# A change to a kernel

A Trainium2 kernel in Tile. Each change is traced through the code before it is run; then its result is given, and at the end why.

## The inputs

From the reference program:

~~~python
D_MODEL = 1024
BATCH = 1
SEQ = 512
DEPTH = 1
D_CONV = D_MODEL // 2
CONV_WIDTH = 31
M_INNER = D_MODEL // 2
M_HEADS = 4
M_HEAD_DIM = M_INNER // M_HEADS
QK_CONV_WIDTH = 4
CHUNK = 64
N_GROUPS = 4
E_PER_GROUP = 8
N_EXPERTS = N_GROUPS * E_PER_GROUP
TOP_K = 2
D_EXPERT = D_MODEL // 2
EXPERT_ROWS = 128
RMS_EPS = 1e-6
LN_EPS = 1e-5
IN_WIDTHS = (D_CONV, D_CONV, M_INNER, M_INNER, M_INNER, M_INNER, M_HEADS, M_HEADS, D_MODEL, D_MODEL)
D_IN = 2 * D_CONV + 4 * M_INNER + 2 * M_HEADS + 2 * D_MODEL
DEPTH_2 = 2
N_A_LAYERS = DEPTH_2 // 2
N_B_LAYERS = DEPTH_2 - N_A_LAYERS
A_HEADS = 8
A_DK = 128
A_DV = 128
A_CONV = 4
A_CHUNK = 64
A_QK = A_HEADS * A_DK
A_V = A_HEADS * A_DV
A_IN = 2 * A_QK + 2 * A_V + 2 * A_HEADS
B_HEADS = 16
B_KV_HEADS = 4
B_GROUP = B_HEADS // B_KV_HEADS
B_DH = 64
B_WINDOW = 128
B_BLOCK = 128
FFN_DIM = 2816
FFN_CONV = 3
EPS = 1e-6
_drawn_inputs = setup_inputs
def setup_inputs(seed=0):
    out = dict(first_inputs(seed))
    for name, value in second_inputs(seed + 1).items():
        if name != "x":
            out[name + "_2"] = value
    return out
def setup_inputs(seed=0):
    import zlib
    import numpy as np
    out = dict(_drawn_inputs(seed))
    spreads = {}
    factors = {'g_norm1': 6.671,
     'conv_dw_b': 5.256,
     'conv_ln_g': 8.0,
     'conv_ln_b': 6.669,
     'qk_conv_b': 7.338,
     'm_norm_g': 8.0,
     'g_norm2': 3.239,
     'b_rg': 8.0,
     'b_re': 8.0,
     'kv_norm_2': 3.631,
     'kv_b_2': 3.668,
     'b_norm_2': 6.147,
     'b_b_q_2': 8.0,
     'b_b_o_2': 9.834,
     'f_conv_b_2': 2.992,
     'b_sinks_2': 7.7}
    for name, (base, spread) in spreads.items():
        noise = np.random.default_rng([zlib.crc32(name.encode()), seed]).standard_normal(out[name].shape)
        drawn = base * np.exp(spread * noise) if base else spread * noise
        out[name] = __import__('jax').numpy.asarray(drawn.astype(out[name].dtype))
    for name, factor in factors.items():
        out[name] = (out[name] * factor).astype(out[name].dtype)
    return out
~~~

## The kernel

This version passes the check below. Parts that the changes do not touch are left out, as marked.

~~~python
from contextlib import ExitStack
import numpy as np
import concourse.bass as bass
import concourse.tile as tile
from concourse import mybir
from concourse.masks import make_identity
F32 = mybir.dt.float32
F32R = mybir.dt.float32r
I32 = mybir.dt.int32
U8 = mybir.dt.uint8
ACTF = mybir.ActivationFunctionType
ALU = mybir.AluOpType
AX = mybir.AxisListType
PSUM = bass.MemoryType.PSUM
DRAM = bass.MemoryType.DRAM
T = 512
NT = 4
D = 1024
KD = 8
EPS = 1e-6
class Net:
    def __init__(self, ctx, tc, a):
        self.ctx, self.tc, self.nc, self.a = ctx, tc, tc.nc, a
        self.pools = {}
        self.n = 0
    def pool(self, name, bufs=1, space=None, ctx=None):
        kw = {} if space is None else {"space": space}
        p = (ctx or self.ctx).enter_context(self.tc.tile_pool(name=name, bufs=bufs, **kw))
        self.pools[name] = p
        return p
    def tl(self, pool, tag, shape, dt=F32, bufs=None):
        self.n += 1
        kw = {} if bufs is None else {"bufs": bufs}
        return self.pools[pool].tile(shape, dt, tag=tag, name=f"{tag}_{self.n}", **kw)
    def act(self, dt=F32, shape=(128, T)):
        return self.tl("act", "act", list(shape), dt)
    def small(self, shape, dt=F32, tag="small"):
        n = 1
        for x in shape[1:]:
            n *= x
        if n >= 64:
            return self.act(dt, shape)
        return self.tl("small", f"{tag}{shape[1:]}{dt}", list(shape), dt)
    def const(self, name, shape, dt=F32):
        return self.pools["cst"].tile(list(shape), dt, name=name, tag=name)
    def setup(self, raw=5, w=3, res=10):
# ... lines 47 to 61 left out
        nc.vector.tensor_copy(out=z[32:40], in_=self.ident[32:40, 32:40])
        nc.scalar.copy(out=self.pick, in_=z)
    def res(self):
        return self.tl("res", "res", [128, T])
    def mm_ps(self):
        return self.tl("ps", "mm", [128, T], F32, bufs=3)
    def wk_ps(self):
        return self.tl("ps", "wk", [128, T], F32, bufs=self.n_wk)
    def raw(self, src, n):
        t = self.tl("raw", "raw", [128, 2048])
        self.nc.sync.dma_start(out=t[:, :n], in_=src)
        return t
    def split_w(self, src, n):
        hi = self.tl("w", "whi", [128, 1024], F32R)
        lo = self.tl("w", "wlo", [128, 1024], F32R)
        self.split(hi[:, :n], lo[:, :n], src)
        return hi, lo
    def split(self, hi, lo, src):
        self.nc.scalar.copy(out=hi, in_=src)
        self.nc.vector.tensor_tensor(out=lo, in0=src, in1=hi.bitcast(F32), op=ALU.subtract)
    def split_act(self, src, scale=None):
        hi, lo = self.act(F32R), self.act(F32R)
        if scale is None:
            self.split(hi, lo, src)
        else:
            self.nc.scalar.activation(out=hi, in_=src, func=ACTF.Copy, scale=scale)
            self.nc.vector.scalar_tensor_tensor(
                out=lo, in0=src, scalar=scale, in1=hi.bitcast(F32), op0=ALU.mult, op1=ALU.subtract)
        return hi, lo
    def dense(self, p, w, x, first=True, last=True, off=0):
        for _ in self.dense_steps(p, w, x, first, last, off):
            pass
    def dense_steps(self, p, w, x, first=True, last=True, off=0):
        wh, wl = w
        n = len(x)
        mm = self.nc.tensor.matmul
        for k, (xh, xl) in enumerate(x):
            s = slice(off + k * 128, off + (k + 1) * 128)
            mm(out=p, lhsT=wh[:, s], rhs=xh, start=first and k == 0, stop=False)
            yield
            mm(out=p, lhsT=wh[:, s], rhs=xl, start=False, stop=False)
            yield
            mm(out=p, lhsT=wl[:, s], rhs=xh, start=False, stop=last and k == n - 1)
            yield
    def rsqrt_cols(self, x, n, scale, eps):
        y = self.small([128, n], tag="rsqrt")
        for _ in self.rsqrt_steps(y, x, n, scale, eps):
            pass
        return y
# ... lines 111 to 131 left out
    def colsums(self, p, src, first=True, last=True, c0=0):
        for i in range(NT):
            self.nc.tensor.matmul(out=p[:, c0 + i:c0 + i + 1], lhsT=src[:, i * 128:(i + 1) * 128], rhs=self.ones,
                                  start=first and i == 0, stop=last and i == NT - 1)
    def sumsq(self, p, hs, gain=None, c0=0, first=True, last=True, direct=False):
        nc = self.nc
        acc = None
        for k, h in enumerate(hs):
            sq = self.act()
            nc.scalar.activation(out=sq, in_=h, func=ACTF.Square, scale=1.0 if gain is None else gain[:, k:k + 1])
            if direct:
                self.colsums(p, sq, first and k == 0, last and k == len(hs) - 1, c0)
            elif k == 0:
                acc = sq
            elif k < len(hs) - 1:
                nc.vector.tensor_tensor(out=acc, in0=acc, in1=sq, op=ALU.add)
            else:
                self.colsums(p, acc, first, False, c0)
                self.colsums(p, sq, False, last, c0)
    def bcast_cols(self, r):
        p = self.wk_ps()
        for i in range(NT):
            self.nc.tensor.matmul(out=p[:, i * 128:(i + 1) * 128], lhsT=r[:, i:i + 1].to_broadcast([128, 128]),
                                  rhs=self.ident, start=True, stop=True)
        return p
    def bcast_sb(self, r):
        pb = self.bcast_cols(r)
        rb = self.act()
        self.nc.scalar.copy(out=rb, in_=pb)
        return rb
    def rms(self, hs, eps=EPS, direct=False):
        p = self.wk_ps()
        self.sumsq(p, hs, direct=direct)
        r = self.rsqrt_cols(p[:, :NT], NT, 1.0 / D, eps)
        return r, self.bcast_sb(r)
    def narrow(self, src, n, x):
# ... lines 168 to 173 left out
        p = self.mm_ps()
        for k, (xh, xl) in enumerate(x):
            mm(out=p[:2 * n], lhsT=wc[:, k], rhs=xh, start=k == 0, stop=False)
            mm(out=p[:n], lhsT=wc[:, k, :n], rhs=xl, start=False, stop=k == KD - 1)
        t, f = self.act(), self.small([128, n])
        nc.scalar.copy(out=t[:2 * n], in_=p[:2 * n])
        nc.vector.tensor_tensor(out=f[:2 * n], in0=self.ident[:2 * n, :n], in1=self.ident[:2 * n, n:2 * n], op=ALU.add)
        o = self.wk_ps()
# ... lines 182 to 197 left out
    def ffn(self, hs, gain, w_up, taps, bias, w_down):
        nc = self.nc
        x = [self.split_act(hs[k], gain[:, k:k + 1]) for k in range(KD)]
        _, rb = self.rms(hs)
        NP = 22
        for half in range(2):
            av = []
            for i in range(half * 11, half * 11 + 11):
# ... lines 206 to 218 left out
                nc.vector.tensor_tensor(out=u, in0=g, in1=ys[1], op=ALU.mult)
                av.append(self.split_act(u))
            new = []
            for m in range(KD):
# ... lines 223 to 227 left out
                h = self.res()
                nc.vector.tensor_tensor(out=h, in0=p, in1=hs[m], op=ALU.add)
                new.append(h)
            hs = new
        return hs
def merge(*gens, fill=None):
    lists = [(g, n) for g, n in gens if g is not None]
    m = len(lists)
    if fill is not None:
        lists.append(fill)
    done = [0] * len(lists)
    alive = [True] * len(lists)
# ... lines 240 to 246 left out
class Delta:
    def delta_consts(self):
        nc = self.nc
        t, c, x, lo, up = (self.act(I32, (128, 128)) for _ in range(5))
        nc.gpsimd.iota(t, pattern=[[0, 128]], base=0, channel_multiplier=1)
        nc.gpsimd.iota(c, pattern=[[1, 128]], base=0, channel_multiplier=0)
        nc.vector.tensor_tensor(out=x, in0=t, in1=c, op=ALU.bitwise_xor)
        nc.vector.tensor_tensor(out=lo, in0=t, in1=c, op=ALU.is_gt)
        nc.vector.tensor_tensor(out=up, in0=c, in1=t, op=ALU.is_gt)
        self.masks = self.const("masks", [128, 14, 64], U8)
        for l in range(7):
            y = self.act(I32, (128, 128))
            nc.vector.tensor_scalar(out=y, in0=x, scalar1=l, scalar2=None, op0=ALU.logical_shift_right)
            for j, m in enumerate((lo, up)):
                b = lambda t: t.rearrange("p (g e c) -> p g e c", e=2, c=1 << l)[:, :, j, :]
                nc.vector.scalar_tensor_tensor(out=self.masks[:, 2 * l + j].rearrange("p (g c) -> p g c", c=1 << l),
                                               in0=b(y), scalar=1.0, in1=b(m), op0=ALU.is_equal, op1=ALU.mult)
    def rows(self, name, p, n):
        nc = self.nc
        t = self.pools["act"].tile([40, T], F32R, tag=name, name=name, bufs=1)
        nc.gpsimd.memset(t.bitcast(F32), 0.0)
        nc.scalar.copy(out=t[0:n], in_=p[0:n])
        nc.vector.tensor_tensor(out=t[32:32 + n], in0=p[0:n], in1=t[0:n].bitcast(F32), op=ALU.subtract)
        return t
    def row_bcast(self, p, rows, h):
        self.nc.tensor.matmul(out=p, lhsT=self.pick[:, h:h + 1].to_broadcast([40, 128]), rhs=rows, start=True, stop=True)
    def delta(self, x2, gf, x, sums, w_gate16, w_head, taps, dtB, alogB, onorm, w_out):
# ... lines 274 to 286 left out
        G = {}
# ... lines 288 to 312 left out
        d = self.small([128, NT, 8])
        nc.vector.tensor_tensor(out=d, in0=G["gl"], in1=G["gc"], op=ALU.subtract)
        nc.scalar.activation(out=G["egc"], in_=G["gc"], func=ACTF.Exp)
        nc.scalar.activation(out=G["egl"], in_=G["gl"], func=ACTF.Exp)
# ... lines 317 to 321 left out
        on = []
        fill = self.dl_gates(w_head, ot, on)
        pre = lambda h: self.dl_pre(st[h], h)
        merge((qkv(1), 3), (pre(0), 2))
        for s in range(9):
            merge((qkv(s + 2) if s < 6 else None, 3), (pre(s + 1) if s < 7 else None, 2),
                  (self.dl_inv(st[s]) if s < 8 else None, 8), (self.dl_scan(st[s - 1], s - 1, ot) if s else None, 5),
                  fill=(fill, 4) if s > 5 else None)
        new = []
        todo = []
        def finish():
            k, p, wp = todo.pop(0)
            self.dense(p, wp, on[7:], first=False, off=7 * 128)
            t, h = self.act(), self.res()
            nc.vector.scalar_tensor_tensor(out=t, in0=x2[k], scalar=gf[:, k:k + 1], in1=rb1, op0=ALU.mult, op1=ALU.mult)
            nc.vector.tensor_tensor(out=h, in0=p, in1=t, op=ALU.add)
            new.append(h)
        while len(on) < 7:
            next(fill)
        for k in range(KD):
            if k % 2 == 0:
# ... lines 343 to 346 left out
            if k == 2:
                for _ in fill:
                    pass
            if k > 1:
# ... lines 351 to 381 left out
    def dl_tile(self, w):
        nc = self.nc
        wp = self.split_w(w, 1024)
        p = self.mm_ps()
        self.dense(p, wp, self.dl_x)
        z = self.act()
        nc.vector.tensor_tensor(out=z, in0=p, in1=self.dl_rb, op=ALU.mult)
        return z
    def dl_proj(self, s, h, w_head, raws):
        nc = self.nc
        w = self.raw(w_head(h), 2048)
        for t, n in enumerate("qkv"):
            if n == "v":
                if h % 2 == 0:
# ... lines 396 to 406 left out
    def dl_gates(self, w_head, ot, on):
        nc = self.nc
        for h in range(8):
# ... lines 410 to 417 left out
            for n in range(NT):
                c = slice(n * 128, n * 128 + 128)
                nc.tensor.transpose(out=pt[:, c], in_=ot[h][:, c], identity=self.ident)
            o = self.act()
            nc.vector.scalar_tensor_tensor(out=o, in0=pt, scalar=self.dl_on, in1=g, op0=ALU.mult, op1=ALU.mult)
            on.append(self.split_act(o))
            yield
    def dl_pre(self, s, h):
# ... lines 426 to 430 left out
        p = self.wk_ps()
        for j, t in enumerate((s["q"], s["k"])):
            sq = self.act()
            nc.scalar.activation(out=sq, in_=t, func=ACTF.Square)
# ... lines 435 to 455 left out
        kT = self.act()
        nc.scalar.copy(out=kT, in_=pk2)
        yield
        pb = self.wk_ps()
        self.row_bcast(pb, self.gc_rows, h)
        dt = self.act()
        for n in range(NT):
            nc.vector.tensor_scalar(out=bl(dt, n), in0=bl(pb, n), scalar1=G["gc"][:, n, h:h + 1], scalar2=0.0,
                                    op0=ALU.subtract, op1=ALU.min)
        nc.scalar.activation(out=dt, in_=dt, func=ACTF.Exp)
        DT = self.act()
        nc.gpsimd.affine_select(out=b3(DT), in_=b3(dt), pattern=[[0, NT], [1, 128]], compare_op=ALU.is_ge, fill=0.0,
                                base=0, channel_multiplier=-1)
        eg = self.act()
# ... lines 470 to 472 left out
        s["qd"] = qd
        pv = self.wk_ps()
        for n in range(NT):
            nc.tensor.transpose(out=bl(pv, n), in_=bl(s["v"], n), identity=self.ident)
        vt = self.act()
        nc.scalar.copy(out=vt, in_=pv)
        s["vt"] = vt
        pG = self.wk_ps()
        for n in range(NT):
            mm(out=bl(pG, n), lhsT=bl(kT, n), rhs=bl(kT, n), start=True, stop=True)
        NTt = self.act()
        for n in range(NT):
            nc.vector.scalar_tensor_tensor(out=bl(NTt, n), in0=bl(pG, n), scalar=G["nbeta"][:, n, h:h + 1],
                                           in1=bl(DT, n), op0=ALU.mult, op1=ALU.mult)
        pA = self.wk_ps()
        for n in range(NT):
            mm(out=bl(pA, n), lhsT=bl(kT, n), rhs=bl(s["q"], n), start=True, stop=True)
        aT = self.act()
        nc.vector.tensor_tensor(out=aT, in0=pA, in1=DT, op=ALU.mult)
        s["aT"] = aT
        s["N"], s["kbe"] = NTt, kbe
        yield
    def dl_inv(self, s):
        nc = self.nc
        mm = nc.tensor.matmul
        b3 = lambda t: t.rearrange("p (n c) -> p n c", n=NT)
        bl = lambda t, n: t[:, n * 128:n * 128 + 128]
        NTt, kbe = s["N"], s["kbe"]
        Tm, Um, Y = self.act(), self.act(), self.act()
        for t in (Tm, Um):
            nc.gpsimd.tensor_copy(out=b3(t), in_=self.ident.unsqueeze(1).to_broadcast([128, NT, 128]))
        nc.gpsimd.memset(Y, 0.0)
        half = lambda t, l, j: t.rearrange("p (n g e c) -> p n g e c", n=NT, e=2, c=1 << l)[:, :, :, j, :]
        c4 = lambda p, l: p[:, :256].rearrange("p (n g c) -> p n g c", n=NT, c=1 << l)
        def put(t, l, j, p):
            m = self.masks[:, 2 * l + j].rearrange("p (g c) -> p g c", c=1 << l)
            nc.vector.copy_predicated(out=half(t, l, j), mask=m.unsqueeze(1).to_broadcast([128, NT, 64 >> l, 1 << l]),
                                      data=p)
        pY = self.wk_ps()
        for n in range(NT):
            nc.tensor.transpose(out=bl(pY, n), in_=bl(NTt, n), identity=self.ident)
        put(Tm, 0, 0, half(pY, 0, 0))
        put(Um, 0, 1, half(NTt, 0, 1))
        yield
        for l in range(1, 7):
            q = lambda p, n: p[:, n * 64:n * 64 + 64]
            pY = self.wk_ps()
            for n in range(NT):
                mm(out=q(pY, n), lhsT=bl(NTt, n), rhs=half(Tm, l, 0)[:, n], start=True, stop=True)
            nc.scalar.copy(out=half(Y, l, 0), in_=c4(pY, l))
            if l < 6:
                pT = self.wk_ps()
                for n in range(NT):
                    mm(out=q(pT, n), lhsT=bl(Um, n), rhs=half(Y, l, 0)[:, n], start=True, stop=True)
                put(Tm, l, 0, c4(pT, l))
                pU = self.wk_ps()
                for n in range(NT):
                    nc.tensor.transpose(out=bl(pU, n), in_=bl(Tm, n), identity=self.ident)
                put(Um, l, 1, half(pU, l, 1))
            else:
                pU = self.wk_ps()
                for n in range(NT):
                    mm(out=q(pU, n), lhsT=bl(Y, n), rhs=half(Um, l, 1)[:, n], start=True, stop=True)
                put(Um, l, 1, c4(pU, l))
            yield
        pc = self.wk_ps()
        for n in range(NT):
            mm(out=bl(pc, n), lhsT=bl(kbe, n), rhs=bl(Um, n), start=True, stop=True)
        kc = self.act()
        nc.scalar.copy(out=kc, in_=pc)
        s["kc"], s["U"] = kc, Um
        yield
    def dl_scan(self, s, h, ot):
        nc, G = self.nc, self.G
        mm = nc.tensor.matmul
        b3 = lambda t: t.rearrange("p (n c) -> p n c", n=NT)
        bl = lambda t, n: t[:, n * 128:n * 128 + 128]
        po = self.tl("ps", "po", [128, T], F32, bufs=1)
        S = None
        for n in range(NT):
            pv = self.wk_ps()
            mm(out=pv[:, :128], lhsT=bl(s["U"], n), rhs=bl(s["vt"], n), start=True, stop=n == 0)
            if n:
                mm(out=pv[:, :128], lhsT=bl(s["kc"], n), rhs=S, start=False, stop=True)
            vn = self.tl("small", "s128", [128, 128], F32, bufs=6)
            nc.vector.tensor_scalar(out=vn, in0=pv[:, :128], scalar1=G["beta"][:, n, h:h + 1], scalar2=None, op0=ALU.mult)
            if n:
                mm(out=bl(po, n), lhsT=bl(s["qd"], n), rhs=S, start=True, stop=False)
            mm(out=bl(po, n), lhsT=bl(s["aT"], n), rhs=vn, start=n == 0, stop=True)
            if n < NT - 1:
                pS = pv[:, 128:256]
                mm(out=pS, lhsT=bl(s["kd"], n), rhs=vn, start=True, stop=True)
                S2 = self.tl("small", "s128", [128, 128], F32, bufs=6)
                if n:
                    nc.vector.scalar_tensor_tensor(out=S2, in0=S, scalar=G["egl"][:, n, h:h + 1], in1=pS,
                                                   op0=ALU.mult, op1=ALU.add)
                else:
                    nc.vector.tensor_copy(out=S2, in_=pS)
                S = S2
            yield
        ss = self.small([128, NT])
        for n in range(NT):
            j = self.tl("small", "s128", [128, 128], F32, bufs=6)
            nc.scalar.activation(out=j, in_=bl(po, n), func=ACTF.Square, accum_out=ss[:, n:n + 1])
        t, t2 = self.small([128, NT]), self.small([128, NT])
        nc.vector.tensor_tensor(out=t, in0=ss, in1=s["rq"], op=ALU.mult)
        nc.vector.tensor_tensor(out=t2, in0=t, in1=s["rq"], op=ALU.mult)
        ro = self.rsqrt_cols(t2, NT, 1.0 / 128, EPS)
        f = self.small([128, NT])
        nc.vector.tensor_tensor(out=f, in0=ro, in1=s["rq"], op=ALU.mult)
        o = self.act()
        nc.vector.tensor_tensor(out=b3(o), in0=b3(po), in1=f.unsqueeze(2).to_broadcast([128, NT, 128]), op=ALU.mult)
        ot[h] = o
        yield
NB = 16
FILL = 12 * [(4, 4, 4)] + 3 * [(4, 4, 3)] + 4 * [(2, 2, 2)]
class Attn:
    def attn_consts(self):
        nc = self.nc
        d = self.const("distM", [128, 256])
        nc.gpsimd.iota(d, pattern=[[-1, 256]], base=128, channel_multiplier=1,
                       allow_small_or_imprecise_dtypes=True)
        nc.gpsimd.affine_select(out=d, in_=d, pattern=[[-1, 256]], compare_op=ALU.is_ge, fill=1e30,
                                base=128, channel_multiplier=1)
        nc.gpsimd.affine_select(out=d, in_=d, pattern=[[1, 256]], compare_op=ALU.is_ge, fill=1e30,
                                base=-1, channel_multiplier=-1)
        self.distM = d
        self.qscale = self.const("qscale", [128, KD])
        self.nslope = self.const("nslope", [128, 16])
        for h in range(16):
            slope = 2.0 ** (-(h + 1) / 2)
            nc.gpsimd.memset(self.nslope[:, h:h + 1], -slope)
            o = 64 * (h % 2)
            nc.gpsimd.memset(self.qscale[o:o + 64, h // 2:h // 2 + 1], 0.125 / slope)
    def attn(self, hs, g_kv, g_q, w_k, b_k, w_v, bvB, w_q, b_q, sinkB, w_o, b_o):
        nc = self.nc
        mm = nc.tensor.matmul
        x = [self.split_act(hs[k], g_kv[:, k:k + 1]) for k in range(KD)]
        r, rb = self.rms(hs)
        bq = self.small([128, KD])
        nc.vector.tensor_tensor(out=bq, in0=b_q, in1=self.qscale, op=ALU.mult)
        nsink = self.small([128, 16])
        nc.vector.tensor_scalar(out=nsink, in0=sinkB, scalar1=-1.0, scalar2=None, op0=ALU.mult)
        kk = [None] * 4
        w = self.raw(w_k, 2048)
        for j in range(2):
            wp = self.split_w(w[:, j * 1024:(j + 1) * 1024], 1024)
            p = self.mm_ps()
            self.dense(p, wp, x)
            z = self.act()
            nc.vector.tensor_tensor(out=z, in0=p, in1=rb, op=ALU.mult)
            nc.scalar.activation(out=z, in_=z, func=ACTF.Identity, bias=b_k[:, j:j + 1])
            for e in range(2):
                hi, lo = kk[2 * j + e] = self.act(F32R), self.act(F32R)
                f = slice(64 * e, 64 * e + 64)
                for o in (e, 1 - e):
                    nc.scalar.copy(out=hi[64 * o:64 * o + 64], in_=z[f])
                    nc.vector.tensor_tensor(out=lo[64 * o:64 * o + 64], in0=z[f], in1=hi[f].bitcast(F32), op=ALU.subtract)
        xq = [self.split_act(hs[k], g_q[:, k:k + 1]) for k in range(KD)]
        w = self.raw(w_v, 2048)
        wv = [self.split_w(w[:, j * 1024:(j + 1) * 1024], 1024) for j in range(2)]
        vt = []
        for i in range(NT):
            p = self.mm_ps()
            for k in range(KD):
                xh, xl = x[k]
                wh, wl = wv[k // 4]
                ws = slice((k % 4) * 256, (k % 4) * 256 + 256)
                ts = slice(i * 128, i * 128 + 128)
                mm(out=p[:, :256], lhsT=xh[:, ts], rhs=wh[:, ws], start=k == 0, stop=False)
                mm(out=p[:, :256], lhsT=xh[:, ts], rhs=wl[:, ws], start=False, stop=False)
                mm(out=p[:, :256], lhsT=xl[:, ts], rhs=wh[:, ws], start=False, stop=k == KD - 1)
            if i % 2 == 0:
                v2 = self.act()
            v = v2[:, (i % 2) * 256:(i % 2) * 256 + 256]
            nc.vector.scalar_tensor_tensor(out=v, in0=p[:, :256], scalar=r[:, i:i + 1], in1=bvB,
                                           op0=ALU.mult, op1=ALU.add)
            vt.append(v)
        qs, oT, new, held, raws = {}, [], [], {}, {}
        def weights(src, m):
            if m % 2 == 0:
                raws[0] = self.raw(src(m // 2), 2048)
            return self.split_w(raws[0][:, (m % 2) * 1024:(m % 2) * 1024 + 1024], 1024)
        def prep(kind, m):
            if kind < 2:
                return weights(w_q if kind == 0 else w_o, m)
        def turn(kind, m, wp):
            if kind == 0:
                p = self.mm_ps()
                yield from self.dense_steps(p, wp, xq)
                z = self.act()
                nc.vector.tensor_tensor(out=z, in0=p, in1=rb, op=ALU.mult)
                nc.scalar.activation(out=z, in_=z, func=ACTF.Identity, scale=self.qscale[:, m:m + 1], bias=bq[:, m:m + 1])
                for o in range(2):
                    q = qs[2 * m + o] = self.act(F32R)
                    h, l = (slice(64 * e, 64 * e + 64) for e in (o, 1 - o))
                    nc.scalar.copy(out=q[h], in_=z[h])
                    nc.vector.tensor_tensor(out=q[l], in0=z[h], in1=q[h].bitcast(F32), op=ALU.subtract)
            elif kind == 1:
                held[m] = self.mm_ps(), wp
                yield from self.dense_steps(held[m][0], wp, oT[:4], last=False)
            else:
                yield from self.dense_steps(*held[m], oT[4:6], first=False, last=False, off=512)
        def turns(units):
            w = prep(*units[0])
            for u, nxt in zip(units, units[1:] + [None]):
                w2 = prep(*nxt) if nxt else None
                yield from turn(*u, w)
                w = w2
        def fill(n):
            for _ in range(n):
                next(work, None)
        work = turns([(0, m) for m in range(KD)] + [(1, m) for m in range(3)] + [(2, m) for m in range(3)])
        with self.tc.manual_schedule(engines={mybir.EngineType.PE}):
            fill(49)
            st = {}
            for i in range(NB + 3):
                if i < NB:
                    g, n = divmod(i, NT)
                    if n == 0:
                        oT += [(self.act(F32R), self.act(F32R)) for _ in range(2)]
                    st[i] = dict(g=g, n=n)
                    self.attn_scores(st[i], [qs[4 * g + h] for h in range(4)], kk[g], nsink, sinkB)
                fill(FILL[i][0])
                if 0 <= i - 1 < NB:
                    self.attn_turn(st[i - 1])
                fill(FILL[i][1])
                if 0 <= i - 2 < NB:
                    self.attn_values(st[i - 2], vt)
                fill(FILL[i][2])
                if 0 <= i - 3:
                    self.attn_out(st.pop(i - 3), oT)
            for _ in work:
                pass
        for m in range(KD):
            if m in held:
                p, wp = held[m]
                self.dense(p, wp, oT[6:], first=False, off=768)
            else:
                wp = weights(w_o, m)
                p = self.mm_ps()
                self.dense(p, wp, oT)
            h = self.res()
            nc.vector.scalar_tensor_tensor(out=h, in0=p, scalar=b_o[:, m:m + 1], in1=hs[m], op0=ALU.add, op1=ALU.add)
            new.append(h)
        return new
    def attn_scores(self, s, qs, kk, nsink, sinkB):
        nc = self.nc
        g, n = s["g"], s["n"]
        nk = 256 if n else 128
        k0 = (n - 1) * 128 if n else 0
        dm = self.distM[:, 256 - nk:]
        qt = slice(n * 128, n * 128 + 128)
        mx = self.small([128, 4])
        ss = s["s"] = []
        col = [slice(j * 256, j * 256 + nk) for j in range(2)]
        ps = []
        for o in range(2):
            p = self.wk_ps()
            for j in range(2):
                for e in range(2):
                    nc.tensor.matmul(out=p[:, col[j]], lhsT=qs[2 * j + o][:, qt], rhs=kk[e][:, k0:k0 + nk],
                                     start=e == 0, stop=e == 1)
            ps.append(p)
        for o in range(2):
            t = self.act()
            for j in range(2):
                h = 2 * j + o
                nc.vector.tensor_tensor_reduce(out=t[:, col[j]], in0=ps[o][:, col[j]], in1=dm, scale=1.0, scalar=-3e38,
                                               op0=ALU.subtract, op1=ALU.max, accum_out=mx[:, h:h + 1])
            ss.append(t)
        hsl = slice(4 * g, 4 * g + 4)
        nm = self.small([128, 4])
        nc.vector.tensor_tensor(out=mx, in0=mx, in1=self.nslope[:, hsl], op=ALU.mult)
        nc.vector.tensor_tensor(out=nm, in0=mx, in1=nsink[:, hsl], op=ALU.min)
        es = self.small([128, 4])
        nc.vector.tensor_tensor(out=es, in0=nm, in1=sinkB[:, hsl], op=ALU.add)
        den = self.small([128, 4])
        for o in range(2):
            for j in range(2):
                h = 2 * j + o
                nc.scalar.activation(out=ss[o][:, col[j]], in_=ss[o][:, col[j]], func=ACTF.Exp,
                                     scale=2.0 ** (-(4 * g + h + 1) / 2), bias=nm[:, h:h + 1], accum_out=den[:, h:h + 1])
        nc.scalar.activation(out=es, in_=es, func=ACTF.Exp)
        nc.vector.tensor_tensor(out=den, in0=den, in1=es, op=ALU.add)
        s["rd"] = self.small([128, 4])
        nc.vector.reciprocal(out=s["rd"], in_=den)
    def attn_turn(self, s):
        nc = self.nc
        nb = 2 if s["n"] else 1
        pts = s["p"] = []
        for j in range(2):
            pt = self.wk_ps()
            t = self.act()
            for o in range(2):
                for b in range(nb):
                    c = slice(o * 256 + b * 128, o * 256 + b * 128 + 128)
                    nc.tensor.transpose(out=pt[:, c], in_=s["s"][j][:, c], identity=self.ident)
            v = lambda x: x if nb == 2 else x.rearrange("p (o k) -> p o k", o=2)[:, :, :128]
            if j == 0:
                nc.vector.tensor_copy(out=v(t), in_=v(pt))
            else:
                nc.scalar.copy(out=v(t), in_=v(pt))
            pts.append(t)
    def attn_values(self, s, vt):
        nc = self.nc
        g, n = s["g"], s["n"]
        nb = 2 if n else 1
        po = self.wk_ps()
        for hh in range(4):
            for b in range(nb):
                c = slice((hh // 2) * 256 + b * 128, (hh // 2) * 256 + b * 128 + 128)
                nc.tensor.matmul(out=po[:, hh * 64:hh * 64 + 64], lhsT=s["p"][hh % 2][:, c],
                                 rhs=vt[n - nb + 1 + b][:, g * 64:g * 64 + 64], start=b == 0, stop=b == nb - 1)
        s["o"] = self.act()
        nc.vector.tensor_tensor(out=s["o"][:, :256].rearrange("p (h d) -> p h d", h=4),
                                in0=po[:, :256].rearrange("p (h d) -> p h d", h=4),
                                in1=s["rd"].unsqueeze(2).to_broadcast([128, 4, 64]), op=ALU.mult)
    def attn_out(self, s, oT):
        n = s["n"]
        qt = slice(n * 128, n * 128 + 128)
        pq = self.wk_ps()
        for j in range(2):
            self.nc.tensor.transpose(out=pq[:, j * 128:j * 128 + 128], in_=s["o"][:, j * 128:j * 128 + 128],
                                     identity=self.ident)
        for j in range(2):
            hi, lo = oT[2 * s["g"] + j]
            self.split(hi[:, qt], lo[:, qt], pq[:, j * 128:j * 128 + 128])
def chain(*gens):
    for g in gens:
        yield from g
class Mixer:
    def ada_step(self, acc, w, cs, k):
        nc = self.nc
        if k == 0:
            nc.vector.tensor_scalar(out=acc, in0=w, scalar1=cs[:, k:k + 1], scalar2=None, op0=ALU.mult)
        else:
            nc.vector.scalar_tensor_tensor(out=acc, in0=w, scalar=cs[:, k:k + 1], in1=acc, op0=ALU.mult, op1=ALU.add)
    def ada_sum(self, accs):
        p = self.wk_ps()
        for j, t in enumerate(accs):
            self.nc.tensor.matmul(out=p[:, j:j + 1], lhsT=t, rhs=self.ones, start=True, stop=True)
        return p
    def ada_put(self, mod, p, b_ada, c, n):
        self.nc.vector.tensor_tensor(out=mod[:, c:c + n], in0=p[:, :n], in1=b_ada[:, c:c + n], op=ALU.add)
    def ada_part(self, w_ada, parts, cs, b_ada, mod):
        for i in parts:
            acc = self.tl("ada", "acc", [128, 1024], F32, 1)
            for k in range(KD):
                w = self.tl("ada", "ada", [128, 1024])
                self.nc.sync.dma_start(out=w, in_=w_ada(i, k // 2)[:, (k % 2) * 1024:(k % 2) * 1024 + 1024])
                self.ada_step(acc, w, cs, k)
                yield
            p = self.ada_sum([acc[:, j * 128:j * 128 + 128] for j in range(8)])
            self.ada_put(mod, p, b_ada, i * 8, 8)
            yield
# ... lines 829 to 869 left out
    def halved(self, name, t):
        o = self.const(name, t.shape)
        self.nc.vector.tensor_scalar(out=o, in0=t, scalar1=0.5, scalar2=None, op0=ALU.mult)
        return o
# ... lines 874 to 905 left out
    def conv_ln(self, ys, g, b, out):
# ... lines 907 to 915 left out
        for i in range(4):
            d = self.act()
            nc.vector.tensor_tensor(out=d, in0=ys[i], in1=mb, op=ALU.subtract)
            ds.append(d)
        self.sumsq(p, ds)
        r = self.rsqrt_cols(p[:, :NT], NT, 1.0 / 512, 1e-5)
        rb = self.bcast_cols(r)
        for i in range(4):
# ... lines 924 to 926 left out
            nc.scalar.activation(out=s, in_=n, func=ACTF.Silu, scale=g[:, i:i + 1], bias=b[:, i:i + 1])
            out.append(self.split_act(s))
            yield
    def ml_gates(self, w8, x, bifB):
# ... lines 931 to 955 left out
        ur, M = self.act(), self.act()[0:4]
        nc.scalar.copy(out=ur[0:4], in_=pr[0:4])
        nc.vector.tensor_tensor_scan(out=M, data0=ur[0:4], data1=ur[0:4], initial=0.0, op0=ALU.max, op1=ALU.max)
        pm = self.wk_ps()
# ... lines 960 to 962 left out
        d = self.small([128, 16])
        nc.vector.tensor_tensor(out=d, in0=f2(nb), in1=pm[:, :16], op=ALU.subtract)
        em = self.const("ml_em", [128, NT, 4])
        nc.scalar.activation(out=f2(em), in_=d, func=ACTF.Exp)
# ... lines 967 to 969 left out
    def ml_proj(self, s, h, w_kqv, x, taps, bias):
        nc = self.nc
        for j in range(2):
            n = 2 - j
            w = self.raw(w_kqv(h, j), n * 1024)
            for e in range(n):
# ... lines 976 to 978 left out
                z = self.act()
                nc.scalar.copy(out=z, in_=p)
                if j == 0:
                    c = (4 if e == 0 else 0) + h
# ... lines 983 to 986 left out
                else:
# ... lines 988 to 991 left out
                    v = self.act()
                    nc.scalar.copy(out=v, in_=pv)
                    s["v"] = v
                yield
    def ml_head(self, s, h, g, out):
# ... lines 997 to 1002 left out
        for n in range(NT):
# ... lines 1004 to 1008 left out
            nc.scalar.activation(out=e, in_=d, func=ACTF.Exp, scale=-1.0)
            nc.gpsimd.affine_select(out=bl(wt, n), in_=e, pattern=[[1, 128]], compare_op=ALU.is_ge, fill=0.0,
                                    base=0, channel_multiplier=-1)
            if n < 3:
# ... lines 1013 to 1016 left out
            P = self.act()
# ... lines 1018 to 1057 left out
    def sig_tiles(self, ws, x, n, out):
        nc = self.nc
        for i in range(n // 2):
            w = self.raw(ws(i), 2048)
            for e in range(2):
                wp = self.split_w(w[:, e * 1024:(e + 1) * 1024], 1024)
                p = self.mm_ps()
                self.dense(p, wp, x)
                s = self.act()
                nc.scalar.activation(out=s, in_=p, func=ACTF.Tanh, scale=0.5)
                out.append(s)
                yield
    def mixer(self, c):
# ... lines 1071 to 1077 left out
        SP, DVE = mybir.EngineType.SP, mybir.EngineType.DVE
        with self.tc.manual_schedule(engines={SP}):
# ... lines 1080 to 1086 left out
            for k in range(KD):
                h = self.act()
                nc.scalar.activation(out=h, in_=ts[k], func=ACTF.Identity, scale=g1[:, k:k + 1], bias=mod[:, k:k + 1])
                x.append(self.split_act(h))
            us = []
            merge((self.glu_conv(c["w_glu"], x, None, None, us), 4), (ada(2), 9))
# ... lines 1093 to 1099 left out
        head = [self.ml_head(st[h], h, mg, hm) for h in range(4)]
        merge((chain(*proj), 12), (ada(3), 9), fill=(conv, 9))
        dense = chain(self.sig_tiles(c["w_o"], x, 4, so), self.sig_tiles(c["w_ga"], x, 8, sga),
                      self.sig_tiles(c["w_gb"], x, 8, sgb))
        merge((conv, 19 * 1.25), (chain(*head), 20 * 1.25), (dense, 20))
        hs = []
        for h in range(4):
            t = self.act()
            nc.vector.scalar_tensor_tensor(out=t, in0=so[h], scalar=1.0, in1=hm[h], op0=ALU.add, op1=ALU.mult)
            hs.append(self.split_act(t))
        for _ in self.conv_ln(ys, c["ln_g"], c["ln_b"], ya):
            pass
        md = []
        late = ada(4, 5)
        for f in range(KD):
# ... lines 1115 to 1119 left out
            self.dense(pa, wp, ya)
            self.dense(pb, wp, hs, off=512)
            t1, t2, m = self.act(), self.act(), self.act()
            nc.vector.scalar_tensor_tensor(out=t1, in0=sga[f], scalar=1.0, in1=pa, op0=ALU.add, op1=ALU.mult)
            nc.vector.scalar_tensor_tensor(out=t2, in0=sgb[f], scalar=1.0, in1=pb, op0=ALU.add, op1=ALU.mult)
            nc.vector.tensor_tensor(out=m, in0=t1, in1=t2, op=ALU.add)
            md.append(self.split_act(m))
        gt = self.halved("gt_half", mod[:, 16:24])
        self.moe_pre(mod, c["g_norm2"], c["w_r"], c["b_r"])
# ... lines 1129 to 1146 left out
NE = 32
R = 84
GR = 3
BIG = 1024.0
FAR = 4096.0
class Moe:
    def moe_prep(self):
        nc = self.nc
        c = {}
        for name, n, pattern, base, ch in (("rev", NE, [[-1, NE]], NE, 0), ("slot", R, [[1, R]], -int(BIG), 0),
                                           ("tokv", NT, [[-256, NT]], int(FAR), -2)):
            c[name] = self.const(name, [128, n])
            nc.gpsimd.iota(c[name], pattern=pattern, base=base, channel_multiplier=ch, allow_small_or_imprecise_dtypes=True)
        self.rev, self.slot, self.tokv = c["rev"], c["slot"], c["tokv"]
        self.yd = self.pools["dram"].tile([2 * T, D], F32, name="yd")
        self.qd = self.pools["dram"].tile([128, NE * 8], F32, name="qd")
        self.od = self.pools["dram"].tile([128, 16], F32, name="od")
# ... lines 1164 to 1192 left out
    def moe_rows(self, x1, rb, hT):
        nc = self.nc
        hs = []
        def scaled(k):
            t, h = self.act(), self.act()
            nc.vector.tensor_tensor(out=t, in0=x1[k], in1=rb, op=ALU.mult)
            nc.scalar.activation(out=h, in_=t, func=ACTF.Identity, scale=self.gg2[:, k:k + 1], bias=self.sh2[:, k:k + 1])
            hs.append(h)
        for k in range(KD):
            scaled(k)
            if k % 2:
                yield
        for k in range(KD):
            p = self.wk_ps()
            for i in range(NT):
                nc.tensor.transpose(out=p[:, i * 128:i * 128 + 128], in_=hs[k][:, i * 128:i * 128 + 128],
                                    identity=self.ident)
            hT.append(self.split_act(p))
            yield
    def first_max(self, x, n, rev, m, o):
# ... lines 1213 to 1227 left out
    def router(self, r, out):
# ... lines 1229 to 1236 left out
        G, E = L[:, :, 0:4], L[:, :, 4:36]
# ... lines 1238 to 1254 left out
        OH, C = self.small([128, NT, NE]), self.small([128, NT + 1, NE])
# ... lines 1256 to 1267 left out
        ps = self.act()
        nc.scalar.copy(out=ps[:, :128 + NE], in_=pp[:, :128 + NE])
        pp3 = pp[:, :128].rearrange("p (n e) -> p n e", n=NT)
        self.qv = self.act(shape=[128, NE, 8])
# ... lines 1272 to 1275 left out
    def router_rest(self, G, gm, m0, m1, oh, pp):
# ... lines 1277 to 1279 left out
        se, pg, dm, ex, s1, rs = (self.small([128, NT], tag="wt") for _ in range(6))
        nc.vector.tensor_tensor(out=d, in0=G, in1=gm.unsqueeze(2).to_broadcast([128, NT, 4]), op=ALU.subtract)
        nc.scalar.activation(out=eg, in_=d, func=ACTF.Exp)
        nc.vector.tensor_reduce(out=se, in_=eg, axis=AX.X, op=ALU.add)
        nc.vector.reciprocal(out=pg, in_=se)
        wt = self.const("wtok", [128, NT, 2])
        nc.vector.tensor_tensor(out=dm, in0=m1, in1=m0, op=ALU.subtract)
        nc.scalar.activation(out=ex, in_=dm, func=ACTF.Exp)
        nc.vector.tensor_scalar(out=s1, in0=ex, scalar1=1.0, scalar2=None, op0=ALU.add)
# ... lines 1289 to 1292 left out
        V = []
# ... lines 1294 to 1330 left out
    def places(self, s, q):
        self.nc.vector.tensor_tensor(out=s, in0=self.slot.unsqueeze(1).to_broadcast([128, NT, R]),
                                     in1=q.unsqueeze(2).to_broadcast([128, NT, R]), op=ALU.is_equal)
    def ex_rows(self, hT, qs, xs):
        nc = self.nc
        n = len(qs)
        s = self.tl("y", "s", [128, NT, GR * R], F32R)
        for i, q in enumerate(qs):
            self.places(s[:, :, i * R:(i + 1) * R], q)
        for k in range(KD):
# ... lines 1341 to 1345 left out
            x = self.act(F32R)
            nc.scalar.copy(out=x[:, :2 * n * R], in_=p[:, :2 * n * R])
            for i in range(n):
                xs[i].append((x[:, i * R:(i + 1) * R], x[:, (n + i) * R:(n + i + 1) * R]))
            yield s
    def three(self, outs, l, w, first, last):
        (lh, ll), (wh, wl) = l, w
        for p, (x, y) in enumerate(((lh, wh), (lh, wl), (ll, wh))):
            for i, o in enumerate(outs):
                self.nc.tensor.matmul(out=o[:R], lhsT=x, rhs=y[:, i * T:(i + 1) * T], start=first and p == 0,
                                      stop=last and p == 2)
# ... lines 1357 to 1372 left out
    def ex_turn(self, a):
        nc = self.nc
        p = self.tl("ps", "xg", [128, T], F32, bufs=2)
        for k in range(4):
            nc.tensor.transpose(out=p[:, k * R:(k + 1) * R], in_=a[:R, k * 128:k * 128 + 128], identity=self.ident[:R, :R])
        ah, al = self.act(F32R), self.act(F32R)
        self.split(ah[:, :4 * R], al[:, :4 * R], p[:, :4 * R])
        return ah, al
    def ex_down(self, a, w_dn, rows):
# ... lines 1382 to 1391 left out
        for i in range(2):
            nc.scalar.copy(out=y[:R, i * T:(i + 1) * T], in_=ys[i][:R])
        nc.gpsimd.indirect_dma_start(out=self.yd, out_offset=bass.IndirectOffsetOnAxis(ap=rows, axis=0), in_=y[:R],
                                     in_offset=None, bounds_check=2 * T - 1, oob_is_err=False)
# ... lines 1396 to 1402 left out
        def side(q):
            nonlocal t
            next(rows, None)
            if q == 1 and a is not None:
                t = self.ex_turn(a)
# ... lines 1408 to 1421 left out
    def moe_more(self, hT, w_gu, w_dn):
# ... lines 1423 to 1425 left out
        with tc.For_i(0, n) as i:
# ... lines 1427 to 1429 left out
            nc.sync.dma_start(out=sh, in_=self.od[:, bass.ds(i, 1)])
            nc.vector.tensor_scalar(out=q, in0=qv[:, 0:4], scalar1=sh, scalar2=None, op0=ALU.subtract)
            x = [[]]
            for s in self.ex_rows(hT, [q], x):
# ... lines 1434 to 1441 left out
    def moe_combine(self, x1, mod, gf, gain):
# ... lines 1443 to 1457 left out
        def first(j):
            for i in range(NT):
                a, b = ys[j, i, 0], ys[j, i, 1]
                nc.scalar.activation(out=a, in_=a, func=ACTF.Copy, scale=self.wt[:, i, 0:1])
                nc.vector.scalar_tensor_tensor(out=b, in0=b, scalar=self.wt[:, i, 1:2], in1=a, op0=ALU.mult, op1=ALU.add)
        def second(k):
            p = self.mm_ps() if k % 2 else self.wk_ps()
            for i in range(NT):
                c = (k % 4) * 128
                nc.tensor.transpose(out=p[:, i * 128:i * 128 + 128], in_=ys[k // 4, i, 1][:, c:c + 128], identity=self.ident)
            t = self.res()
            nc.vector.scalar_tensor_tensor(out=t, in0=p, scalar=mod[:, 40 + k:41 + k], in1=x1[k], op0=ALU.mult,
                                           op1=ALU.add)
            x2.append(t)
        def third(k):
            x.append(self.split_act(x2[k], gg[:, k:k + 1]))
            sq = self.act()
            nc.scalar.activation(out=sq, in_=x2[k], func=ACTF.Square)
            for i in range(NT):
                nc.tensor.matmul(out=sums[:, 2 * i:2 * i + 2], lhsT=sq[:, i * 128:i * 128 + 128], rhs=g2[:, k],
                                 start=k + i == 0, stop=k == KD - 1 and i == NT - 1)
# ... lines 1479 to 1488 left out
    def two_norms(self, sums):
        nc = self.nc
        sv = sums[:, :8].rearrange("p (n c) -> p c n", c=2)
        v = self.small([128, 2, NT])
        t = self.small([128, NT])
        nc.vector.tensor_scalar(out=v[:, 0], in0=sv[:, 0], scalar1=1.0 / D, scalar2=EPS, op0=ALU.mult, op1=ALU.add)
        nc.vector.tensor_scalar(out=t, in0=v[:, 0], scalar1=EPS, scalar2=None, op0=ALU.mult)
        nc.vector.scalar_tensor_tensor(out=v[:, 1], in0=sv[:, 1], scalar=1.0 / D, in1=t, op0=ALU.mult, op1=ALU.add)
        rr = self.rsqrt_cols(v.rearrange("p c n -> p (c n)"), 8, 1.0, 0.0)
        return rr[:, 0:4], rr[:, 4:8]
VEC = [("c", 8), ("b_ada", 48), ("g_norm1", 8), ("g_norm2", 8), ("g_final", 8), ("dw_b", 4), ("ln_g", 4), ("ln_b", 4),
# ... lines 1500 to 1502 left out
ROW = [("b_if", 8), ("b_r", 36), ("dt", 8), ("alog", 8), ("sink", 16), ("b_v", 256)]
def views(t, spec):
    out, o = {}, 0
    for name, n in spec:
        out[name] = t[:, o:o + n]
        o += n
    return out
class Kernel(Net, Delta, Attn, Mixer, Moe):
    def run(self):
# ... lines 1512 to 1517 left out
        def load_consts():
            nc.sync.dma_start(out=vec[:, 64:], in_=a["vec"][:, 64:])
            nc.sync.dma_start(out=row, in_=a["row"].to_broadcast([128, nr]))
# ... lines 1521 to 1550 left out
        with ExitStack() as ph:
            self.pool("act", 50, ctx=ph)
            with ExitStack() as q:
                self.pool("ps", 1, PSUM, ctx=q)
                self.n_wk = 4
                x2, x, sums = self.moe_combine(x1, mod, c["g_final"], c["a_norm"])
                hs = self.delta(x2, c["g_final"], x, sums, a["a_g"], two("a_h"), c["a_w"], c["dt"],
                                c["alog"], c["a_onorm"], two("a_o"))
            with ExitStack() as q:
                self.pool("ps", 1, PSUM, ctx=q)
                self.n_wk = 5
                for l in range(2):
                    hs = self.ffn(hs, c["f_norm"][:, 8 * l:8 * l + 8], lambda i: a["f_up"][l, i],
                                  c["f_w"][:, 3 * l:3 * l + 3], c["f_b"][:, 44 * l:44 * l + 44],
                                  lambda s, m: a["f_dn"][l, s, m])
                    if l == 0:
                        hs = self.attn(hs, c["kv_norm"], c["b_norm"], a["b_k"][0], c["b_k"], a["b_v"], c["b_v"],
                                       two("b_q"), c["b_q"], c["sink"], two("b_o"), c["b_o"])
                p = self.wk_ps()
                self.sumsq(p, hs)
                rb = self.bcast_cols(self.rsqrt_cols(p[:, :NT], NT, 1.0 / D, EPS))
                for k in range(KD):
                    o = self.act()
                    nc.vector.scalar_tensor_tensor(out=o, in0=hs[k], scalar=c["final"][:, k:k + 1], in1=rb,
                                                   op0=ALU.mult, op1=ALU.mult)
                    nc.sync.dma_start(out=a["out"][k], in_=o)
# ... lines 1577 to 1579 left out
    def tiles(w):
        k, n = w.shape
        return w.reshape(k // 128, 128, n // 128, 128).transpose(2, 1, 0, 3).reshape(n // 128, 128, k)
    def pairs(t):
        return t.reshape(len(t) // 2, 2, 128, -1).transpose(0, 2, 1, 3).reshape(len(t) // 2, 128, -1)
# ... lines 1585 to 1621 left out
def kernel(**inputs):
# ... lines 1623 to 1626 left out
    for name, x in host_layout({k: np.asarray(v) for k, v in inputs.items()}).items():
        arrays[f"in_{name}_dram"] = x
        args[name] = nc.dram_tensor(f"in_{name}_dram", x.shape, mybir.dt.from_np(x.dtype), kind="ExternalInput").ap()
    args["out"] = nc.dram_tensor("out_0_dram", (KD, 128, T), F32, kind="ExternalOutput").ap()
# ... lines 1631 to 1635 left out
~~~

## The check

Each version is built for the chip and then run in the instruction-level simulator with its race detector on. The run must end, and the outputs must be finite and agree with the reference within bounds. A version can fail by a data race, a semaphore race, a deadlock, NaN or inf, wrong values, a read of memory that it has not written, or a refusal by the build. The simulator fills memory that was never written with NaN and refuses most reads of bytes that still belong to an earlier tile. Tile gives a tile its slot at its first write; tiles of one tag take their slots in the order in which the code first writes them, while other ready work may be reordered; a deadlock over slots is found when the kernel is built.

## Change 1, to the kernel above

~~~diff
--- before.py
+++ after.py
@@ -585,7 +585,7 @@
         ot[h] = o
         yield
 NB = 16
-FILL = 12 * [(4, 4, 4)] + 3 * [(4, 4, 3)] + 4 * [(2, 2, 2)]
+FILL = 12 * [(4, 4, 4)] + 3 * [(3, 3, 2)] + 4 * [(2, 2, 2)]
 class Attn:
     def attn_consts(self):
         nc = self.nc
@@ -613,7 +613,7 @@
         nc.vector.tensor_tensor(out=bq, in0=b_q, in1=self.qscale, op=ALU.mult)
         nsink = self.small([128, 16])
         nc.vector.tensor_scalar(out=nsink, in0=sinkB, scalar1=-1.0, scalar2=None, op0=ALU.mult)
-        kk = [None] * 4
+        kk, zk = [None] * 4, []
         w = self.raw(w_k, 2048)
         for j in range(2):
             wp = self.split_w(w[:, j * 1024:(j + 1) * 1024], 1024)
@@ -621,16 +621,11 @@
             self.dense(p, wp, x)
             z = self.act()
             nc.vector.tensor_tensor(out=z, in0=p, in1=rb, op=ALU.mult)
+            zk.append(z)
             nc.scalar.activation(out=z, in_=z, func=ACTF.Identity, bias=b_k[:, j:j + 1])
-            for e in range(2):
-                hi, lo = kk[2 * j + e] = self.act(F32R), self.act(F32R)
-                f = slice(64 * e, 64 * e + 64)
-                for o in (e, 1 - e):
-                    nc.scalar.copy(out=hi[64 * o:64 * o + 64], in_=z[f])
-                    nc.vector.tensor_tensor(out=lo[64 * o:64 * o + 64], in0=z[f], in1=hi[f].bitcast(F32), op=ALU.subtract)
-        xq = [self.split_act(hs[k], g_q[:, k:k + 1]) for k in range(KD)]
         w = self.raw(w_v, 2048)
         wv = [self.split_w(w[:, j * 1024:(j + 1) * 1024], 1024) for j in range(2)]
+        xq = []
         vt = []
         for i in range(NT):
             p = self.mm_ps()
@@ -648,6 +643,14 @@
             nc.vector.scalar_tensor_tensor(out=v, in0=p[:, :256], scalar=r[:, i:i + 1], in1=bvB,
                                            op0=ALU.mult, op1=ALU.add)
             vt.append(v)
+            xq += [self.split_act(hs[k], g_q[:, k:k + 1]) for k in (2 * i, 2 * i + 1)]
+        for j, z in enumerate(zk):
+            for e in range(2):
+                hi, lo = kk[2 * j + e] = self.act(F32R), self.act(F32R)
+                f = slice(64 * e, 64 * e + 64)
+                for o in (e, 1 - e):
+                    nc.scalar.copy(out=hi[64 * o:64 * o + 64], in_=z[f])
+                    nc.vector.tensor_tensor(out=lo[64 * o:64 * o + 64], in0=z[f], in1=hi[f].bitcast(F32), op=ALU.subtract)
         qs, oT, new, held, raws = {}, [], [], {}, {}
         def weights(src, m):
             if m % 2 == 0:
@@ -684,7 +687,7 @@
                 next(work, None)
         work = turns([(0, m) for m in range(KD)] + [(1, m) for m in range(3)] + [(2, m) for m in range(3)])
         with self.tc.manual_schedule(engines={mybir.EngineType.PE}):
-            fill(49)
+            fill(61)
             st = {}
             for i in range(NB + 3):
                 if i < NB:
~~~

### Trace

1. The hunks, in order.
- Hunk 1: `FILL` rows 12 to 14 go from (4,4,4-1) to (3,3,2); this alters how many steps of `work` fall between attention stages.
- Hunk 2: adds the list `zk`.
- Hunk 3: keeps both `z` tiles (tag "act") in `zk`, removes the `kk` split and the `xq` build, sets `xq = []`.
- Hunk 4: builds two `xq` pairs per trip of the V loop; the `kk` split follows that loop.
- Hunk 5: `fill(49)` becomes `fill(61)`.

2. Length of `work`. `dense_steps` yields three times per pair. Kind 0: 8 × 24 = 192. Kind 1: 3 × 12 = 36. Kind 2: 3 × 6 = 18. Total 246. Old: 49 + 144 + 33 + 24 = 250. New: 61 + 144 + 24 + 24 = 253. `next(work, None)` absorbs the excess.

3. Is `qs` filled in time? The tail of `turn(0, m)` runs on call 24(m+1)+1. `attn_scores` at i=4g needs m = 2g, 2g+1, so call 48g+49. The new count before trip i ≤ 12 is 61+12i: i=0 gives 61 ≥ 49, i=4 109 ≥ 97, i=8 157 ≥ 145, i=12 205 ≥ 193. Every key exists.

4. Does kind 1 read `oT[:4]` before it is written? Its first matmul is call 193. Old: count 193 is reached in the last fill of i=11 (181 → 193). New: before i=11 the count is 61+132 = 193, so call 193 is the last of `fill(FILL[10][2])`, calls 190 to 193. `oT[0:2]` is finished by `attn_out` of stage 3 at i=6. `oT[2:4]` is finished by stage 7, at the end of i=10, after that fill. Of the matmuls, call 193 issues only `mm(out=p, lhsT=wh[:, s], rhs=xh, start=first and k == 0` with k=0, reading `oT[0]`, complete since i=6. Pair k=2 is first read on call 199, inside i=11, after `self.attn_out(st.pop(7), oT)`. All four column blocks are written by then.

5. Kind 2 reads `oT[4:6]`, finished by stage 11 at the end of i=14. Its first matmul is call 229. New counts: 205 before i=12, then 213, 221, and 229 at the end of the fills of i=14. So call 229 is the last of `fill(FILL[14][2])`, and it precedes `self.attn_out(st.pop(i - 3), oT)` for stage 11. Old counts: 193, 204, 215, 226 at the end of i=14, so call 229 fell in i=15.

6. Is call 229 truly the first kind 2 matmul? Call c issues the c-th matmul: call 1 runs to the first `yield`, after matmul 1. Matmuls 1 to 192 are kind 0, consistent with call 193 running the tail of m=7, and with the constant 49 = 48+1. Matmuls 193 to 228 are kind 1. Matmul 229 is kind 2, m=0, k=0, `rhs=xh` with `xh = oT[4][0]`, all 512 columns. Recount: 61 + 12×12 = 205; 3 × (3+3+2) = 24; sum 229.

7. What does `oT[4][0]` hold then? It is allocated at i=8 (g=2). `self.split(hi[:, qt], lo[:, qt], ...)` writes columns 0:128 at i=11 (stage 8), 128:256 at i=12, 256:384 at i=13, 384:512 at i=14 (stage 11). Matmul 229 comes in program order before the last write. Tile tracks it as a read followed by a write, so the copy into columns 384:512 is ordered after the matmul. Those 128 columns of the slot were never written under this tile's name; the "act" pool of 50 slots has cycled many times, so they still belong to an earlier tile, and the simulator refuses that read.

8. Remaining places. `xq` keeps the order k = 0,1 / 2,3 / 4,5 / 6,7 and is complete before `fill(61)`. `zk[j]` gets its bias by the in-place activation before the moved split reads it. The `lo` write with o = 1−e reads `hi[f]`, written on the first pass o = e; both inputs start on the same partition.

9. Slots of "act" before the attention loop: `x` 16, `rb` 1, `zk` 2, `v2` 2, `xq` 16 give 37. `x` is released after the V loop, then `kk` takes 8. The peak is under 50. Inside the loop `qs` tiles come one trip earlier, a small growth; the full live count there is not formed here, so a slot deadlock is possible but not shown.

10. PSUM tag "mm", 3 slots: `held[0]` is first written on call 193, after the tail of m=7 reads its tile; three held tiles fill three slots, unchanged. Tag "whi" slot count is in `setup`, partly left out; the order of `prep` and `turn` is unchanged.

11. Weighing. Steps 5 to 7 give a fault on every schedule: matmul 229 reads `oT[4][0][:, 384:512]` before stage 11 writes it. A slot deadlock at build would come earlier but is only a possibility. The forecast is a refused read of bytes that belong to another tile.

Verdict before the run: it reads memory that it has not written, or goes out of bounds (chance of passing: 4 in 100).

### Result

The version read memory that it had not written, or went out of bounds.

~~~text
RuntimeError: Attempt to read data for sbuf tensor act_4175_17969 (id: 3396) accessed memory that's potentially conflicting with
  - act_3985_17174 (line 34, 
~~~

## Trying a fix

Step 7 found this: matmul 229 reads `oT[4][0]` before stage 11 fills it. The 190 between act_4175 and act_3985 is the creation distance from `xq[3][1]` to `oT[4][0]`. `FILL` rows 12 to 14 must total at most 23 calls.

~~~diff
--- before.py
+++ after.py
@@ -586,5 +586,5 @@
         yield
 NB = 16
-FILL = 12 * [(4, 4, 4)] + 3 * [(3, 3, 2)] + 4 * [(2, 2, 2)]
+FILL = 12 * [(4, 4, 4)] + 3 * [(3, 2, 2)] + 4 * [(2, 2, 2)]
 class Attn:
     def attn_consts(self):
~~~

The counts become 205, 212, 219 and 226, so matmul 229 falls in i=15, after `attn_out` of stage 11. The sum is 61 + 144 + 21 + 24 = 250, which covers the 246 steps. Calls up to 212 keep their places. The failing version got through the build, so a slot deadlock from this small delay is unlikely. A second fault in the moved `kk` or `xq` lines remains possible, but their reads check out. Chance of passing: 92 in 100.

The patched version passed the check.

The run confirms that holding the count at 226 until stage 11 is written closes the refused read, with no slot deadlock behind it; the patched version was not run on a chip. This cures the fault and gives up three filler calls across i=12 to 14. The forecast's "Calls up to 212 keep their places" is false: call 211 moves from the second fill of i=12 to the third, harmlessly.

## Why change 1 failed

Tile takes the dependencies in the order in which the code issues the accesses, so a read placed before the last write of its tile cannot wait for that write, under `manual_schedule` or without it.

In the original kernel the count after the fills of i=14 was 49 + 144 + 33 = 226, so call 229 fell in i=15, after `self.attn_out(st.pop(i - 3), oT)` for stage 11.

By the code, a chip would be harmed too (not run): stale columns would be added into `held[0]` for tokens 384 to 511.

The trace in hindsight. The forecast was right. Steps 5 to 7 decided it. Step 9 left a slot deadlock open; the program was built and simulated, so none arose. Steps 9 and 10 left the full "act" count and the "whi" slot count unformed, the latter resting on left-out `setup`. The patched version keeps the count of 193 before i=11, and the finding of step 4 holds there: of `oT`, call 193 reads only the finished `oT[0]`.

To carry over. When fill counts that advance a generator between pipeline stages change, recount on which call each consumer first reads each tile. Check that this call comes after the stage that writes the last column block that it reads.
